# A change to a kernel

A Trainium2 kernel in raw Bass. Each change is traced through the code before it is run; then its result is given, and at the end why.

## The inputs

From the reference program:

~~~python
D_MODEL = 1024
BATCH = 1
SEQ = 256
DEPTH = 2
MLA_HEADS = 8
MLA_NOPE = 64
MLA_ROPE = 32
MLA_QK = MLA_NOPE + MLA_ROPE
MLA_V = 64
MLA_Q_RANK = 384
MLA_KV_RANK = 256
ROPE_BASE = 10000.0
Q_BLOCK = 128
GLA_HEADS = 4
GLA_DK = 64
GLA_DV = 128
GLA_GATE_RANK = 16
GLA_TAU = 16.0
GLA_CHUNK = 64
S5_CH = 512
S5_GROUP = 16
S5_GROUPS = S5_CH // S5_GROUP
S5_STATE = 64
S5_DT_MIN = 0.001
S5_DT_MAX = 0.1
N_BRANCH = 3
BRANCH_W = 512
D_FF = 4 * D_MODEL
EPS = 1e-6
IN_SIZES = (MLA_Q_RANK, MLA_KV_RANK, MLA_ROPE,
            GLA_HEADS * GLA_DK, GLA_HEADS * GLA_DK, GLA_HEADS * GLA_DV, GLA_GATE_RANK, GLA_HEADS * GLA_DV,
            S5_CH,
            N_BRANCH * D_MODEL)
D_IN = sum(IN_SIZES)
DEPTH_2 = 1
HEAD_DIM = 64
HEADS_PER_GROUP = 8
DILATED_GROUPS = ((128, 1), (512, 4), (2048, 16))
N_GROUPS = len(DILATED_GROUPS)
N_ATTN_HEADS = N_GROUPS * HEADS_PER_GROUP
ATTN_W = N_ATTN_HEADS * HEAD_DIM
ATTN_OUT_W = HEADS_PER_GROUP * HEAD_DIM
BLOCK = 128
RMS_EPS = 1e-6
def setup_inputs(seed=0):
    out = dict(first_inputs(seed))
    for name, value in second_inputs(seed + 1).items():
        if name != "x":
            out[name + "_2"] = value
    return out
def setup_inputs(seed=0):
    import zlib
    import numpy as np
    out = dict(_drawn_inputs(seed))
    spreads = {}
    factors = {'mla_q_norm_g': 8.0,
     'mla_kv_norm_g': 8.0,
     'mla_q_head_g': 8.0,
     'mla_k_head_g': 8.0,
     'gla_b_gate': 2.752,
     'gla_out_g': 5.876,
     's5_lam_re': 64.0,
     's5_b_re': 3.423,
     's5_b_im': 3.375,
     's5_c_re': 3.444,
     's5_c_im': 3.448,
     's5_b_glu': 48.772,
     'gate_b': 8.0,
     'rel_bias_table_2': 8.005,
     'b_glu_2': 18.075,
     'b_dw_2': 9.731,
     'b_conv_ln_2': 18.719,
     'b_conv_out_2': 12.407,
     'g_post_ffn_2': 8.524,
     'g_pre_mix_2': 6.216,
     'g_conv_ln_2': 6.663,
     'g_post_mix_2': 7.252}
    for name, (base, spread) in spreads.items():
        noise = np.random.default_rng([zlib.crc32(name.encode()), seed]).standard_normal(out[name].shape)
        drawn = base * np.exp(spread * noise) if base else spread * noise
        out[name] = __import__('jax').numpy.asarray(drawn.astype(out[name].dtype))
    for name, factor in factors.items():
        out[name] = (out[name] * factor).astype(out[name].dtype)
    return out
~~~

## The kernel

This version passes the check below. Parts that the changes do not touch are left out, as marked.

~~~python
import numpy as np
P = 128
T = 256
NT = T // P
DM = 1024
KD = DM // P
DEPTH = 2
HEADS, NOPE, ROPE, VD = 8, 64, 32, 64
QK = NOPE + ROPE
QR, KVR = 384, 256
GH, GDK, GDV, GRANK, CHUNK = 4, 64, 128, 16, 64
S5C, S5G, S5I, S5N = 512, 32, 16, 64
SJ = S5G * S5N // P
# ... lines 14 to 30 left out
SLAB = 1024
RING = 3
ROWS = {}
# ... lines 34 to 39 left out
        ROWS[name] = (at, n)
        at += n
    return at
N_ROWS = _rows()
# ... lines 44 to 106 left out
SPLIT = ("w_in_z", "w_out", "w_ff1", "w_ff2")
# ... lines 108 to 113 left out
def build(nc, A, consts_dram, oneh_dram, where, out_dram, scratch):
# ... lines 115 to 121 left out
    A = dict(A, w_in_z=A["w_in"])
    SLABS = first_slabs()
    NS = len(SLABS)
    SPN = split_counts(SLABS, SPLIT)
    def is_split(slab):
        return slab[0] in SPLIT
    def is_split2(slab):
        return slab[0] in SPLIT2
    I_Z, I_GV, I_UQ, I_UKV, I_GATE = 0, 19, 23, 27, 29
    I_BRB, I_GLU, I_BRA, I_BRC, I_OUT, I_FF = 53, 57, 59, 63, 67, 75
# ... lines 132 to 142 left out
    with ctx:
        def sb(name, shape, dt=f32, c=ctx):
            return c.enter_context(nc.sbuf_tensor(name, shape, dt))
        def sem(name):
            return ctx.enter_context(nc.semaphore(name))
        def sig(name, per, base=0):
            return Signal(sem(name), per, base)
        xt = sb("xt", [P, NT, DM])
# ... lines 151 to 156 left out
        w_hi = [sb(f"w_hi{i}", [P, SLAB], f32r) for i in range(RING)]
        w_lo = [sb(f"w_lo{i}", [P, SLAB], f32r) for i in range(RING)]
        sq = sb("sq", [P, KD, T])
        cst = sb("cst", [P, consts_dram.shape[1]])
# ... lines 161 to 166 stand in the diff
        cols = sb("cols", [P, P])
        def C(name, p0=0, p1=P):
            at, n = where[name]
            return cst[p0:p1, at:at + n]
# ... lines 171 to 184 left out
        nb = sb("nb", [P, 8], c=first)
# ... lines 186 to 215 left out
        ps = ctx.enter_context(nc.psum_tensor("ps", [P, 8 * 512], f32))
        def bank(i):
            return ps[:, 512 * i:512 * i + 512]
        P_DT, P_LR, P_TH, P_TA, P_R, P_FRE, P_FIM, P_X0, P_X1, P_X2, P_N, P_F, P_A, P_SQ = range(14)
# ... lines 220 to 222 left out
        def SP(i):
            return bank(2)[:, SJ * i:SJ * i + SJ]
# ... lines 225 to 228 left out
        PG = [bank(i) for i in range(PG_BANKS)]
        PO = bank(2)
        PY = bank(3)
        PA = [bank(4 + i) for i in range(4)]
        PAall = ps[:, 2048:4096]
        NP = KD // 2
        def piece(x, p):
            return x[:, 2 * p:2 * p + 2, :]
        def tok(x, i):
            return x[:, i // 2, 512 * (i % 2):512 * (i % 2) + 512]
# ... lines 239 to 242 left out
        def ps_piece(p):
            return PAall[:, 2 * T * p:2 * T * p + 2 * T].rearrange("p (a t) -> p a t", t=T)
        def ps_half(k, b):
            at = 2048 * (k - 1) + DM * b
# ... lines 247 to 253 stand in the diff
        evac = sig("evac", NU, 1)
        act_step = sig("act_step", STEPS_ACT)
        dve_step = sig("dve_step", STEPS_DVE)
        consts_in = sig("consts_in", 0)
        x_in = [sig(f"x_in{b}", 0) for b in range(NT)]
        vec_in = sig("vec_in", 16 * (len(ROWS) + 2))
        mat_in = sig("mat_in", 16 * 6)
        vec_T = sig("vec_T", 1)
        cols_ok = sig("cols_ok", 1)
# ... lines 263 to 269 stand in the diff
        ml_ok = sig("ml_ok", NP)
# ... lines 271 to 330 left out
        x_end = sig("x_end", NP, NP)
        stored = sig("stored", 0)
        def up_at(c):
            return I_FF if c == 0 else I_FF + 4 * c - 2
        def down_at(c):
            return I_FF + 4 * c + (4 if c < NCH - 1 else 2)
# ... lines 337 to 345 stand in the diff
        L = DEPTH
        J_GLU, J_Q, J_K, J_V, J_GATE, J_CO, J_AO, J_MO, J_FF = 0, 16, 28, 40, 52, 68, 76, 80, 88
# ... lines 348 to 409 left out
        def col2(name, i=0):
            at = ROWS2[name][0] + i
# ... lines 412 to 418 stand in the diff
            return J_FF + 6 * c + (8 if c < NC2 - 1 else 4)
# ... lines 420 to 424 left out
        def norm_rows(act, A_, l, k, b, ready):
# ... lines 426 to 428 left out
            A_(tok(sqt, 2 * b), tok(xt, 2 * b), ACT.Square, accum_out=c[0]).then_inc(norm_sq.s, 1)
            act.wait_ge(norm_sq.s, norm_sq(l, n + 1))
            A_(c[1], c[0], ACT.Identity, scale=1.0 / DM, bias=C("eps")).then_inc(norm_ln.s, 1)
            act.wait_ge(*ready(2 * b + 1))
            A_(tok(sqt, 2 * b + 1), tok(xt, 2 * b + 1), ACT.Square, accum_out=c[2]).then_inc(norm_sq.s, 1)
            act.wait_ge(norm_sq.s, norm_sq(l, n + 2))
            act.wait_ge(norm_ln.s, norm_ln(l, n + 1))
# ... lines 436 to 446 stand in the diff
                    dve.wait_ge(ht_ps.s, ht_ps(l, j // 2 + 1))
                ins = V.tensor_scalar(hN[:, j, :], ps_h(j), gain_col(gain, j), None, ALU.mult)
                if j % 2:
                    ins.then_inc(hf_ok.s, 1)
        def norm_lo(dve, stt, l, gain_col, gain, at=0):
            for j in range(KD):
                if j % 2 == 0:
                    dve.wait_ge(hh_ok.s, hh_ok(l, at + j // 2 + 1))
                ins = stt(h_lo[:, j, :], ps_h(j), gain_col(gain, j), h_hi[:, j, :],
                          ALU.mult, ALU.subtract)
# ... lines 457 to 467 stand in the diff
            act.wait_ge(hf_ok.s, hf_ok(l, at + p + 1))
            A_(piece(h_hi, p), ps_piece(p), ACT.Copy).then_inc(mh_ok.s, 1)
        def merged(dve, tt, stt, l, first_slab, g, other, at, factor):
            for p in range(NP + 1):
                if p < NP:
                    dve.wait_ge(used.s, used(l, first_slab + p + 1))
# ... lines 474 to 476 left out
                if p:
                    dve.wait_ge(mh_ok.s, mh_ok(l, p))
                    tt(piece(h_lo, p - 1), ps_piece(p - 1), piece(h_hi, p - 1), ALU.subtract).then_inc(ml_ok.s, 1)
        def down(MM, l, w, f, k, first_k, last_k, blocks=(0, 1)):
            by_rows(MM, l, w, f_hi[f], f_lo[f], k, first_k, last_k, ps_tok, blocks)
        def by_rows(MM, l, w, f_h, f_l, k, first_k, last_k, out, blocks=(0, 1)):
# ... lines 483 to 494 stand in the diff
            for k in range(KD - RING):
# ... lines 496 to 503 left out
        def second_vectors(sp):
            for name, (at, n) in ROWS2.items():
                src = A[name + "_2"][0:1].rearrange("o (j p) -> (o j) p", p=P)
                sp.dma_start(rows[at:at + n, :], src).then_inc(vec2_in.s, 16)
# ... lines 508 to 519 left out
        def second_band(sp, part):
            n = 6
            band = bass.AP(scratch.tensor, 384 * n * part, [[1, P], [384, n], [1, 2 * P]])
            sp.dma_start(BB[:, n * part:n * part + n, :], band).then_inc(bb_in.s, 16)
        def sp_second(sp):
# ... lines 525 to 536 stand in the diff
                        spread = bass.AP(A[name].tensor, 0, [[0, P], [1, DM]])
                        sp.dma_start(gp[:, r, :], spread).then_inc(gp_in.s, 16)
                if i == 2:
                    sp.wait_ge(x_end.s, x_end(L, 0))
            for b in range(NT):
                sp.wait_ge(post_ok.s, 4 + 2 * b + 2)
                sp.dma_start(out_dram[0, P * b:P * b + P, :], xt[:, b, :]).then_inc(stored.s, 16)
            sp.wait_ge(stored.s, 16 * NT)
        def pool_second(pool):
            for i in range(N2):
                _, _, kt, _, n = SL2[i]
# ... lines 548 to 556 stand in the diff
            step = [0]
            def link(ins):
                step[0] += 1
                ins.then_inc(step2_a.s, 1)
                act.wait_ge(step2_a.s, step[0])
            def prep(upto):
                while ready[0] < min(upto, N2):
                    i = ready[0]
                    ready[0] += 1
# ... lines 566 to 574 stand in the diff
                for n, (o, i, f, kw) in enumerate(writes):
                    ins = A_(o, i, f, **kw)
                    if n == len(writes) - 1:
                        ins.then_inc(evac.s, 1)
            def rms(src, n, dst, eps="eps"):
                act.preload_act_table_set("natural_log_exp_and_others")
                link(A_(dst, src, ACT.Ln, scale=1.0 / n, bias=C(eps)))
                return A_(dst, dst, ACT.Exp, scale=-0.5)
            def pre_norm(k):
# ... lines 584 to 591 stand in the diff
                    if j % 2:
                        ins.then_inc(hh_ok.s, 1)
            def post_norm(k, slab):
                act.preload_act_table_set("natural_log_exp_and_others")
                for b in range(NT):
                    if b == 0:
                        act.wait_ge(tm_out.s, tm_out(L, 3 * k - 1))
                    else:
                        act.wait_ge(used.s, used(L, slab + 1))
                    c = slice(16 + b, 17 + b)
                    link(A_(sqt[:, b, :], ps_half(k, b), ACT.Square, accum_out=nt[:, c]))
                    link(A_(nt[:, c], nt[:, c], ACT.Ln, scale=1.0 / DM, bias=C("eps4" if k == 1 else "eps")))
# ... lines 604 to 613 stand in the diff
                    act.wait_ge(glu_ok.s, j - 1)
                evacuate(V_GLU + j, J_GLU + 2 * j + 1, [
                    (fr[:, j % 2, 0, :], b[:, 0, :], ACT.Identity, dict(bias=col2("b_glu", j))),
                    (fr[:, j % 2, 1, :], b[:, 1, :], ACT.Tanh, dict(scale=0.5, bias=nb2[:, j:j + 1]))])
            for r, (V0, J0, dst) in enumerate(((V_Q, J_Q, q2), (V_K, J_K, k2))):
                for u in range(6):
                    src = PG[(V0 + u) % 3].rearrange("p (n c) -> p n c", c=P)
# ... lines 621 to 629 left out
            A_(rs[:, T:2 * T], PY[:, 0:T], ACT.Copy, scale=1.0 / DM).then_inc(mu_ok.s, 1)
# ... lines 631 to 638 left out
            def take_pair(pr):
                act.wait_ge(pv2_ps.s, pr + 1)
                A_(o2[:, pr, :].rearrange("p (n c) -> p n c", c=P), o2_ps(pr), ACT.Copy).then_inc(o2_ok.s, 1)
            exps(0)
            act.wait_ge(ln_ps.s, 1)
            rms(PY[:, 0:T], DM, rs[:, 0:T], "eps_ln").then_inc(ln_rs.s, 1)
            for n in range(16):
# ... lines 646 to 649 left out
                A_(PT2[n % 2][:, 0:w], ps[:, PT_AT:PT_AT + w], ACT.Copy).then_inc(pt2_ok.s, 1)
# ... lines 651 to 656 left out
                if n in (2, 3):
                    for j in range(4 * (n - 2), 4 * (n - 2) + 4):
                        A_(sq[:, j, :], CA[:, j, :], ACT.Tanh, scale=0.5, bias=nb2[:, 8 + j:9 + j]).then_inc(lnt_ok.s, 1)
# ... lines 660 to 672 left out
            for p in range(NP):
                merged_hi(act, A_, L, NP, p)
                prep(J_MO + p + 1)
# ... lines 676 to 682 stand in the diff
                u = V_FF + 2 * c
                th, gt, up_ = ffb[c % 2]
                evacuate(u, up2_at(c) + 1, [(gt, pair(u % 3), ACT.Copy, {}),
# ... lines 686 to 689 left out
        def dve_second(dve):
            V = nc.vector
            step = [0]
            def link(ins):
                step[0] += 1
                ins.then_inc(step2_d.s, 1)
                dve.wait_ge(step2_d.s, step[0])
# ... lines 697 to 700 left out
            def post_norm(k):
                for i in range(4):
# ... lines 703 to 706 left out
                    stt(y, y, nt[:, 16 + b:17 + b], gp[:, k - 1, 512 * (i % 2):512 * (i % 2) + 512],
                        ALU.mult, ALU.mult).then_inc(post_pr.s, 1)
# ... lines 709 to 716 stand in the diff
                dve.wait_ge(evac.s, evac(L, V_GLU + j + 1))
                stt(Up[:, j, CONVW - 1:], fr[:, j % 2, 1, :], 1.0, fr[:, j % 2, 0, :], ALU.add, ALU.mult)\
# ... lines 719 to 781 left out
            dve.wait_ge(evac.s, evac(L, V_CO + 4))
            stt(gc, gc, 1.0, hN[:, :, :], ALU.add, ALU.mult).then_inc(co_ok.s, 1)
            dve.wait_ge(co_ok.s, 1)
# ... lines 785 to 792 stand in the diff
                dve.wait_ge(evac.s, evac(L, V_FF + 2 * c + 2))
                if c >= 2:
                    dve.wait_ge(used.s, used(L, down2_at(c - 2) + 2))
# ... lines 796 to 798 left out
                stt(f_lo[c % 2][:, :, :], gt, 0.5, f_hi[c % 2][:, :, :], ALU.mult, ALU.subtract).then_inc(ff2_ok.s, 1)
            post_norm(2)
        def pe_second(pe):
            MM = nc.tensor.matmul
            ones = C("ones")
            def split_mm(out, w, x, first_k, last_k, skip=False):
                MM(out, w[0], x[0], start=first_k, stop=False, skip_group_check=skip)
                MM(out, w[0], x[1], start=False, stop=False, skip_group_check=skip)
# ... lines 807 to 813 stand in the diff
            def product32(i, out, c0, x, fresh=None):
                w, _ = weights(i)
                kt = SL2[i][2]
                for k in range(kt):
                    if fresh is not None and k % 2 == 0:
                        pe.wait_ge(hf_ok.s, hf_ok(L, NP * fresh + k // 2 + 1))
                    last = MM(out, w[:, k, c0:c0 + P], x[:, k, :], start=k == 0, stop=k == kt - 1)
                return last
            def free(u):
                pe.wait_ge(evac.s, evac(L, max(u - PG_BANKS + 1, 0)))
            def product(i, out, c0, x_hi, x_lo, fresh=None):
                wh, wl = weights(i)
                kt = SL2[i][2]
                for k in range(kt):
                    if fresh is not None and k % 2 == 0:
                        pe.wait_ge(hl_ok.s, hl_ok(L, NP * fresh + k // 2 + 1))
# ... lines 830 to 832 left out
            def token_major(out, w, half):
                for b in range(NT):
                    tb = slice(P * b, P * b + P)
                    for k in range(4):
                        x, first_k = 4 * half + k, half == 0 and k == 0 and b == 0
# ... lines 838 to 846 left out
            def tiles(J0, V0, lo, hi):
                for t in range(lo, hi):
# ... lines 849 to 856 left out
                    last.then_inc(used.s, 1)
# ... lines 858 to 925 left out
            def up(c):
                for s in range(2):
                    u = V_FF + 2 * c + s
                    free(u)
                    for m in range(2):
                        product(up2_at(c) + 2 * s + m, pair(u % 3)[:, m, :], 0, h_hi, h_lo,
                                fresh=None if c or s or m else 1).then_inc(used.s, 1)
# ... lines 933 to 947 left out
        def _(sp):
            sp.wait_ge(rows_zero.s, 1)
            sp.dma_start(cst[:, :], consts_dram).then_inc(consts_in.s, 16)
            for b in range(NT):
                sp.dma_start(xt[:, b, :], A["x"][0, P * b:P * b + P, :]).then_inc(x_in[b].s, 16)
            for l in range(DEPTH):
                one = slice(l, l + 1)
                def vectors(v):
                    one = slice(v, v + 1)
                    for name, (at, n) in ROWS.items():
                        src = A[name][one]
                        if name.startswith("s5_lam"):
                            src = src.rearrange("o (j g) n -> (o j) (g n)", g=2)
                        elif name == "s5_d":
                            src = src.rearrange("o (q g) i -> (o q) (g i)", q=4)
                        elif "head_g" in name:
                            pass
                        else:
                            src = src.rearrange("o (j p) -> (o j) p", p=P)
                        sp.dma_start(rows[at:at + n, 0:src.shape[1]], src).then_inc(vec_in.s, 16)
# ... lines 968 to 970 left out
                def load(i):
                    w, r0, kt, c0, n = SLABS[i]
                    src = A[w][one, r0:r0 + kt * P, c0:c0 + n].rearrange("o (k p) n -> (o p) k n", p=P)
# ... lines 974 to 981 stand in the diff
                        for r, name in enumerate(("s5_b_re", "s5_b_im")):
                            for g in range(2):
                                mat = A[name][one].rearrange("o (j g) n i -> (o g) n j i", g=2)[g]
                                sp.dma_start(Bn[64 * g:64 * g + 64, r, :, :], mat).then_inc(mat_in.s, 16)
# ... lines 986 to 992 stand in the diff
                        vectors(0)
                    if i == I_FF + 6:
# ... lines 995 to 1012 left out
        def _(pool):
            for l in range(DEPTH):
                for i in range(NS):
                    _, _, kt, _, n = SLABS[i]
# ... lines 1017 to 1025 stand in the diff
        def _(act):
            step = [0]
            def link(ins, l):
                step[0] += 1
                ins.then_inc(act_step.s, 1)
                act.wait_ge(act_step.s, act_step(l, step[0]))
# ... lines 1032 to 1034 left out
            for l in range(DEPTH):
                step[0] = 0
                ready = [0]
                def prep(upto):
                    while ready[0] < min(upto, NS):
                        i = ready[0]
                        ready[0] += 1
# ... lines 1042 to 1050 stand in the diff
                    act.wait_ge(used.s, used(l, last + 1))
                    for n, (o, i, f, kw) in enumerate(writes):
# ... lines 1053 to 1060 stand in the diff
                        if j % 2:
# ... lines 1062 to 1074 stand in the diff
                        wr = [(Z[:, Z_KPE - 1, :], PG[u % PGF][:, 0:T], ACT.Copy, {}),
                              (Z[0:QK, Z_KPE, :], PG[u % PGF][0:QK, T:2 * T], ACT.Copy, {})]
# ... lines 1077 to 1102 left out
                    if u == 7:
# ... lines 1104 to 1106 left out
                        A_(PA[0], PA[0], ACT.Exp, scale=-0.5).then_inc(lat_rs.s, 1)
# ... lines 1108 to 1110 left out
                for r, dst in enumerate((BT, CT)):
                    act.wait_ge(bc_ps.s, bc_ps(l, r + 1))
                    src = ps[:, 2048:3072]
                    A_(dst[:, :, :, :].rearrange("p r q n -> p (r q n)"), src, ACT.Copy).then_inc(bc_T.s, 1)
# ... lines 1115 to 1194 left out
                def take_pair(pr):
                    act.wait_ge(pv_ps.s, pv_ps(l, pr + 1))
                    A_(o[:, pr, :], PO[:, 0:T], ACT.Copy).then_inc(o_pair.s, 1)
                exps(0)
                for n in range(8):
# ... lines 1200 to 1207 left out
                    A_(PTs[n % 2][:, 0:w], PA[3][:, 0:w], ACT.Copy).then_inc(pt_ok.s, 1)
                    if n == 0:
                        act.wait_ge(evac.s, evac(l, gate_use(5) + 1))
                        A_(G[:, KD:KD + 4, :], G[:, KD:KD + 4, :], ACT.Tanh, scale=0.5).then_inc(gates_t.s, 1)
# ... lines 1212 to 1223 left out
                for p in range(NP):
                    merged_hi(act, A_, l, NP, p)
                    prep(I_OUT + p + 1)
# ... lines 1227 to 1234 stand in the diff
                    evacuate(U_FF + c, up_at(c) + 1,
                             [(fr[:, c % 2, :, :], pair((U_FF + c) % PGF), ACT.Relu, {})])
                prep(NS)
# ... lines 1238 to 1240 left out
        def _(dve):
# ... lines 1242 to 1244 left out
            def link(ins):
                step[0] += 1
                ins.then_inc(dve_step.s, 1)
                dve.wait_ge(dve_step.s, dve_step(lay[0], step[0]))
# ... lines 1249 to 1258 left out
            for l in range(DEPTH):
                step[0] = 0
                lay[0] = l
# ... lines 1262 to 1281 stand in the diff
                lim = cols[:, ROWS["s5_lam_im"][0]:ROWS["s5_lam_im"][0] + SJ]
                link(V.tensor_scalar(SS(S_LRE), cols[:, a:a + SJ], -1e-4, None, ALU.min))
                mul(SP(P_LR), SS(S_LRE), SP(P_DT))
# ... lines 1285 to 1436 left out
                for n in (1, 2):
                    src = d1 if n == 1 else d0[:, 1, :, :]
# ... lines 1439 to 1470 left out
                def maxima(n):
# ... lines 1472 to 1475 left out
                    diag = s2[:, :, w - P:w]
# ... lines 1477 to 1511 left out
                for p in range(NP):
                    dve.wait_ge(used.s, used(l, I_BRB + p + 1))
# ... lines 1514 to 1517 left out
                for p in range(NP):
                    dve.wait_ge(used.s, used(l, I_BRA + p + 1))
# ... lines 1520 to 1524 left out
                for i in range(4):
                    if i < 3:
                        dve.wait_ge(tm_out.s, tm_out(l, i + 1))
# ... lines 1528 to 1535 stand in the diff
                    dve.wait_ge(evac.s, evac(l, U_FF + c + 1))
                    if c >= 2:
                        dve.wait_ge(used.s, used(l, down_at(c - 2) + 2))
# ... lines 1539 to 1541 left out
                    if l == DEPTH - 1 and c == C_TAB:
                        dve.wait_ge(brow_ps.s, 1)
                        V.tensor_copy(brow, PY[0:24, 0:384]).then_inc(brow_ok.s, 1)
                    if l == DEPTH - 1 and c == C_TAB + 1:
                        dve.wait_ge(cols2_ps.s, 1)
                        V.tensor_copy(cols[:, 0:N_ROWS2], PY[:, 256:256 + N_ROWS2]).then_inc(cols2_ok.s, 1)
                        V.tensor_copy(wc[:, :, :].rearrange("p j k -> p (j k)"), PY[:, 0:KD * CONVW]).then_inc(cols2_ok.s, 1)
                        dve.wait_ge(cols2_ok.s, 2)
                        a = ROWS2["b_glu"][0] + KD
                        V.tensor_scalar(nb2[:, 0:8], cols[:, a:a + 8], 0.5, None, ALU.mult).then_inc(cols2_ok.s, 1)
                        a = ROWS2["b_conv_ln"][0]
                        V.tensor_scalar(nb2[:, 8:16], cols[:, a:a + 8], 0.5, None, ALU.mult).then_inc(cols2_ok.s, 1)
                for i in range(4):
                    if i < 3:
                        dve.wait_ge(tm_out.s, tm_out(l, 3 + i + 1))
                    else:
                        dve.wait_ge(used.s, used(l, NS))
                    tt(tok(xt, i), ps_tok(i), tok(xt, i), ALU.add).then_inc(x_end.s, 1)
# ... lines 1560 to 1562 left out
        def _(pe):
            MM = nc.tensor.matmul
            def split_mm(out, w, x, first_k, last_k, skip=False):
                a = MM(out, w[0], x[0], start=first_k, stop=False, skip_group_check=skip)
                MM(out, w[0], x[1], start=False, stop=False, skip_group_check=skip)
# ... lines 1568 to 1579 stand in the diff
                        pe.wait_ge(hf_ok.s, hf_ok(l, NP * fresh + k // 2 + 1))
                    last = MM(out, w[:, k, c0:c0 + n], x[:, x0 + k, :], start=k == 0, stop=k == kt - 1)
                return last
# ... lines 1583 to 1589 stand in the diff
                        pe.wait_ge(hl_ok.s, hl_ok(l, NP * fresh + k // 2 + 1))
                    last = split_mm(out, (wh[:, k, c0:c0 + n], wl[:, k, c0:c0 + n]),
                                    (x_hi[:, x0 + k, :], x_lo[:, x0 + k, :]), k == 0, k == kt - 1)
                return last
            def token_major(out, w, half):
                for b in range(NT):
                    tb = slice(P * b, P * b + P)
                    for k in range(4):
                        x, first_k = 4 * half + k, half == 0 and k == 0 and b == 0
# ... lines 1599 to 1604 left out
            for l in range(DEPTH):
# ... lines 1606 to 1610 left out
                def gates(lo, hi):
                    for i in range(lo, hi):
# ... lines 1613 to 1616 left out
                        product32(l, I_GATE + i, pair(u % PGF)[:, i % 2, :], 0, P, hN).then_inc(used.s, 1)
# ... lines 1618 to 1620 left out
                nc.tensor.transpose(PY[:, 0:N_ROWS], rows[0:N_ROWS, :], C("ident", 0, N_ROWS)[:, 0:N_ROWS])
                nc.tensor.transpose(PY[:, P:P + SJ], dtr[:, 2:2 + P], C("ident", 0, SJ)[:, 0:SJ])\
                    .then_inc(vec_T.s, 1)
                x_to_h(pe, l, 0, 1)
                for t, (c0, n) in enumerate(Z_COLS):
# ... lines 1626 to 1630 left out
                    product(l, i, out, 0, n, h_hi, h_lo, fresh=None if t else 0).then_inc(used.s, 1)
# ... lines 1632 to 1675 left out
                def outputs(h):
                    g, j0 = h // 2, 2 * (h % 2)
                    WA, WB, WC, WD = W4[h % 2]
# ... lines 1679 to 1681 left out
                    terms = ((0, WB), (1, WC))
# ... lines 1683 to 1708 left out
                for s in range(2):
# ... lines 1710 to 1719 left out
                    for b in range(NT):
                        tb = slice(P * b, P * b + P)
# ... lines 1722 to 1739 left out
                        last = nc.tensor.transpose(PO[:, c:c + P], e3[:, t, P * b:P * b + P], C("ident"))
# ... lines 1741 to 1856 left out
                for s in range(2):
# ... lines 1858 to 1862 left out
                    last.then_inc(used.s, 1)
# ... lines 1864 to 1871 left out
                def up(c):
                    for m in range(2):
# ... lines 1874 to 1877 left out
                        product(l, i, pair((U_FF + c) % PGF)[:, m, :], 0, P, h_hi, h_lo,
                                fresh=None if c or m else 1).then_inc(used.s, 1)
                up(0)
                for c in range(NCH):
                    if l == DEPTH - 1 and c == C_TAB:
                        pe.wait_ge(tab_in.s, 16 * 8)
                        MM(PY[0:24, 0:384], tabl, oneh, start=True, stop=True).then_inc(brow_ps.s, 1)
                    if l == DEPTH - 1 and c == C_TAB + 1:
# ... lines 1886 to 1890 left out
                        nc.tensor.transpose(PY[:, 256:256 + N_ROWS2], rows[0:N_ROWS2, :],
                                            C("ident", 0, N_ROWS2)[:, 0:N_ROWS2]).then_inc(cols2_ps.s, 1)
# ... lines 1893 to 1895 left out
                    for blocks in (((0, 1),) if c < NCH - 1 else ((0,), (1,))):
                        for k in range(2):
# ... lines 1898 to 1904 stand in the diff
ROWS2 = {}
# ... lines 1906 to 1952 left out
def kernel(**inputs):
# ... lines 1954 to 1962 left out
    for name in _INS + _INS2:
        a = _np.ascontiguousarray(inputs[name])
        arrays[f"in_{name}_dram"] = a
        A[name] = nc.dram_tensor(f"in_{name}_dram", a.shape, _mybir.dt.from_np(a.dtype), kind="ExternalInput").ap()
# ... lines 1967 to 1973 left out
~~~

## The check

Each version is built for the chip and then run in the instruction-level simulator with its race detector on. The run must end, and the outputs must be finite and agree with the reference within bounds. A version can fail by a data race, a semaphore race, a deadlock, NaN or inf, wrong values, a read of memory that it has not written, or a refusal by the build. The simulator fills memory that was never written with NaN and refuses most reads of bytes that still belong to an earlier tile.

## Change 1, to the kernel above

~~~diff
--- before.py
+++ after.py
@@ -161,6 +161,7 @@
         raw = [sb(f"raw{i}", [P, SLAB]) for i in range(RING)]
         rs = sb("rs", [P, 2 * T])
         nt = sb("nt", [P, 20])
+        diag = [rs[:, P * b:P * b + P] for b in range(NT)]
         sqt = sq[:, :, :].rearrange("p a t -> p (a t)").rearrange("p (b n) -> p b n", b=NT)
         fr = sb("fr", [P, 2, 2, T])
         rows = sb("rows", [P, P])
@@ -247,7 +248,11 @@
             return ps[:, at:at + DM]
         def ps_h(j):
             return PAall[:, T * j:T * j + T]
-        loaded = [sig(f"loaded{i}", 16 * len(range(i, NS, RING))) for i in range(RING)]
+        loaded = [sem(f"loaded{i}") for i in range(RING)]
+        def load_sem(l, i):
+            return loaded[(NS * l + i) % RING]
+        def load_count(l, i):
+            return 16 * ((NS * l + i) // RING + 1)
         hi_done = sig("hi_done", SPN[NS])
         lo_done = sig("lo_done", SPN[NS], 1)
         used = sig("used", NS, 1)
@@ -263,7 +268,7 @@
         norm_sq = sig("norm_sq", 8)
         norm_ln = sig("norm_ln", 8)
         norm_rs = sig("norm_rs", 4)
-        xs_ok = sig("xs_ok", 8)
+        dg_ok = sig("dg_ok", 4)
         ht_ps = sig("ht_ps", 2 * NP)
         tm_out = sig("tm_out", 6)
         mh_ok = sig("mh_ok", NP)
@@ -337,9 +342,9 @@
         def col(name, i=0, p0=0, p1=P):
             at = ROWS[name][0] + i
             return cols[p0:p1, at:at + 1]
-        def slab_w(i, part):
+        def slab_w(l, i, part):
             w, r0, kt, c0, n = SLABS[i]
-            return part[i % RING][:, 0:kt * n].rearrange("p (k n) -> p k n", k=kt)
+            return part[(NS * l + i) % RING][:, 0:kt * n].rearrange("p (k n) -> p k n", k=kt)
         SL2 = second_slabs()
         N2 = len(SL2)
         SPN2 = split_counts(SL2, SPLIT2)
@@ -412,7 +417,7 @@
             return cols[:, at:at + 1]
         def slab2(i, part):
             w, r0, kt, c0, n = SL2[i]
-            return part[i % RING][:, 0:kt * n].rearrange("p (k n) -> p k n", k=kt)
+            return part[(NS * L + i) % RING][:, 0:kt * n].rearrange("p (k n) -> p k n", k=kt)
         def up2_at(c):
             return J_FF if c == 0 else J_FF + 6 * c - 2
         def down2_at(c):
@@ -436,11 +441,8 @@
             A_(c[3], c[2], ACT.Ln, scale=1.0 / DM, bias=c[1]).then_inc(norm_ln.s, 1)
             act.wait_ge(norm_ln.s, norm_ln(l, n + 2))
             A_(c[3], c[3], ACT.Exp, scale=-0.5).then_inc(norm_rs.s, 1)
-        def norm_scale(dve, V, l, k, b):
-            c = 4 * (2 * k + b) + 3
-            dve.wait_ge(norm_rs.s, norm_rs(l, 2 * k + b + 1))
-            for i in (2 * b, 2 * b + 1):
-                V.tensor_scalar(tok(sqt, i), tok(xt, i), nt[:, c:c + 1], None, ALU.mult).then_inc(xs_ok.s, 1)
+            act.wait_ge(norm_rs.s, norm_rs(l, 2 * k + b + 1))
+            A_(diag[b], C("ident"), ACT.Copy, scale=c[3]).then_inc(dg_ok.s, 1)
         def norm_h(dve, V, l, gain_col, gain):
             for j in range(KD):
                 if j % 2 == 0:
@@ -457,11 +459,12 @@
                 if j % 2:
                     ins.then_inc(hl_ok.s, 1)
         def x_to_h(pe, l, k, b):
+            pe.wait_ge(dg_ok.s, dg_ok(l, 2 * k + b + 1))
             for j in range(KD):
-                if j % 4 == 0:
-                    pe.wait_ge(xs_ok.s, xs_ok(l, 4 * k + 2 * b + j // 4 + 1))
-                last = nc.tensor.transpose(PAall[:, T * j + P * b:T * j + P * b + P], sqt[:, b, P * j:P * j + P],
-                                           C("ident"))
+                if k == 0 and l and b == 0 and j == 4:
+                    pe.wait_ge(x_end.s, x_end(l, 0))
+                last = nc.tensor.matmul(PAall[:, T * j + P * b:T * j + P * b + P], xt[:, b, P * j:P * j + P],
+                                        diag[b], start=True, stop=True)
                 if b == 1 and j % 2:
                     last.then_inc(ht_ps.s, 1)
         def merged_hi(act, A_, l, at, p):
@@ -483,12 +486,15 @@
             wh, wl = (x[:, 0, :] for x in w)
             for b in blocks:
                 tb = slice(P * b, P * b + P)
-                for x, y, n in ((f_h, wh, 0), (f_h, wl, 1), (f_l, wh, 2)):
-                    for h in range(2):
-                        last = MM(out(2 * b + h), x[:, k, tb], y[:, 512 * h:512 * h + 512],
-                                  start=first_k and n == 0, stop=last_k and n == 2, skip_group_check=True)
-                        if last_k and n == 2 and 2 * b + h < 3:
-                            last.then_inc(tm_out.s, 1)
+                terms = ((f_h, wh, 0), (f_h, wl, 1), (f_l, wh, 2))
+                order = [(t, h) for t in terms for h in range(2)]
+                if last_k:
+                    order = [(t, h) for h in range(2) for t in terms]
+                for (x, y, n), h in order:
+                    last = MM(out(2 * b + h), x[:, k, tb], y[:, 512 * h:512 * h + 512],
+                              start=first_k and n == 0, stop=last_k and n == 2, skip_group_check=True)
+                    if last_k and n == 2 and 2 * b + h < 3:
+                        last.then_inc(tm_out.s, 1)
             if NT - 1 in blocks:
                 last.then_inc(used.s, 1)
         def projection(pe, MM, l, weights):
@@ -525,12 +531,14 @@
             for i in range(N2):
                 w, r0, kt, c0, n = SL2[i]
                 j = i - RING
-                if j < 0 or is_split2(SL2[j]):
-                    sp.wait_ge(lo_done.s, lo_done(L, SPN2[max(j + 1, 0)]))
+                if j < 0:
+                    sp.wait_ge(lo_done.s, lo_done(L - 1, SPN[NS + j + 1]))
+                elif is_split2(SL2[j]):
+                    sp.wait_ge(lo_done.s, lo_done(L, SPN2[j + 1]))
                 else:
                     sp.wait_ge(used.s, used(L, j + 1))
                 src = A[w + "_2"][0, r0:r0 + kt * P, c0:c0 + n].rearrange("(k p) n -> p k n", p=P)
-                sp.dma_start(slab2(i, raw), src).then_inc(loaded[i % RING].s, 16)
+                sp.dma_start(slab2(i, raw), src).then_inc(load_sem(L, i), 16)
                 if i == J_CO:
                     sp.wait_ge(conv_ok.s, 1)
                     for r, name in enumerate(("g_post_mix_2", "g_post_ffn_2")):
@@ -548,9 +556,9 @@
                 if not is_split2(SL2[i]):
                     continue
                 pool.wait_ge(hi_done.s, hi_done(L, SPN2[i + 1]))
-                pool.wait_ge(used.s, used(L, max(i - RING + 1, 0)))
-                nc.gpsimd.tensor_tensor(out=w_lo[i % RING][:, 0:kt * n], in0=raw[i % RING][:, 0:kt * n],
-                                        in1=w_hi[i % RING][:, 0:kt * n], op=ALU.subtract).then_inc(lo_done.s, 1)
+                pool.wait_ge(used.s, used(L, i - RING + 1))
+                nc.gpsimd.tensor_tensor(out=w_lo[(NS * L + i) % RING][:, 0:kt * n], in0=raw[(NS * L + i) % RING][:, 0:kt * n],
+                                        in1=w_hi[(NS * L + i) % RING][:, 0:kt * n], op=ALU.subtract).then_inc(lo_done.s, 1)
         def act_second(act):
             A_ = nc.scalar.activation
             ready = [0]
@@ -566,9 +574,9 @@
                     if not is_split2(SL2[i]):
                         continue
                     _, _, kt, _, n = SL2[i]
-                    act.wait_ge(loaded[i % RING].s, loaded[i % RING](L, 16 * (i // RING + 1)))
-                    act.wait_ge(used.s, used(L, max(i - RING + 1, 0)))
-                    A_(w_hi[i % RING][:, 0:kt * n], raw[i % RING][:, 0:kt * n], ACT.Copy).then_inc(hi_done.s, 1)
+                    act.wait_ge(load_sem(L, i), load_count(L, i))
+                    act.wait_ge(used.s, used(L, i - RING + 1))
+                    A_(w_hi[(NS * L + i) % RING][:, 0:kt * n], raw[(NS * L + i) % RING][:, 0:kt * n], ACT.Copy).then_inc(hi_done.s, 1)
             def evacuate(u, last, writes):
                 prep(last + RING)
                 act.wait_ge(used.s, used(L, last + 1))
@@ -584,8 +592,10 @@
                 for b in range(NT):
                     norm_rows(act, A_, L, k - 1, b,
                               lambda i: (x_end.s, x_end(L, i + 1 - NP)) if k == 1 else (post_ok.s, i + 1))
-            def h_rounded(k, gain):
+            def h_rounded(k, gain, upto):
                 for j in range(KD):
+                    if j == 4:
+                        prep(upto)
                     if j % 2 == 0:
                         act.wait_ge(ht_ps.s, ht_ps(L, NP * k + j // 2 + 1))
                     ins = A_(h_hi[:, j, :], ps_h(j), ACT.Copy, scale=col2(gain, j))
@@ -604,10 +614,10 @@
                     A_(nt[:, c], nt[:, c], ACT.Exp, scale=-0.5).then_inc(post_rs.s, 1)
                     if b == 0:
                         prep(slab + 3)
+            prep(1)
             pre_norm(1)
             act.wait_ge(cols2_ok.s, 4)
-            prep(2)
-            h_rounded(0, "g_pre_mix")
+            h_rounded(0, "g_pre_mix", 2)
             for j in range(KD):
                 b = pair((V_GLU + j) % 3)
                 if j >= 2:
@@ -676,7 +686,7 @@
             prep(J_FF)
             post_norm(1, J_FF - 1)
             pre_norm(2)
-            h_rounded(1, "g_pre_ffn")
+            h_rounded(1, "g_pre_ffn", J_FF + 3)
             for c in range(NC2):
                 if c >= 2:
                     act.wait_ge(ff2_ok.s, c - 1)
@@ -709,8 +719,6 @@
                     dve.wait_ge(post_pr.s, 4 * (k - 1) + i + 1)
                     tt(tok(xt, i), tok(xt, i), y, ALU.add).then_inc(post_ok.s, 1)
             dve.wait_ge(cols2_ok.s, 4)
-            norm_scale(dve, V, L, 0, 0)
-            norm_scale(dve, V, L, 0, 1)
             norm_lo(dve, stt, L, col2, "g_pre_mix")
             link(V.memset(Up[:, :, 0:CONVW - 1], 0.0))
             def glu(j):
@@ -785,8 +793,6 @@
             merged(dve, tt, stt, L, J_AO, g, gc, 0, 1.0)
             dve.wait_ge(gp_in.s, 32)
             post_norm(1)
-            norm_scale(dve, V, L, 1, 0)
-            norm_scale(dve, V, L, 1, 1)
             norm_lo(dve, stt, L, col2, "g_pre_ffn", NP)
             for c in range(NC2):
                 th, gt, up_ = ffb[c % 2]
@@ -807,7 +813,7 @@
                 return MM(out, w[1], x[0], start=False, stop=last_k, skip_group_check=skip)
             def weights(i):
                 if not is_split2(SL2[i]):
-                    pe.wait_ge(loaded[i % RING].s, loaded[i % RING](L, 16 * (i // RING + 1)))
+                    pe.wait_ge(load_sem(L, i), load_count(L, i))
                     return slab2(i, raw), None
                 pe.wait_ge(lo_done.s, lo_done(L, SPN2[i + 1]))
                 return slab2(i, w_hi), slab2(i, w_lo)
@@ -974,8 +980,10 @@
                     if i == 2:
                         sp.wait_ge(x_end.s, x_end(l, 0))
                     j = i - RING
-                    if j < 0 or is_split(SLABS[j]):
-                        sp.wait_ge(lo_done.s, lo_done(l, SPN[max(j + 1, 0)]))
+                    if j < 0:
+                        sp.wait_ge(lo_done.s, lo_done(l - 1, SPN[NS + j + 1]) if l else 1)
+                    elif is_split(SLABS[j]):
+                        sp.wait_ge(lo_done.s, lo_done(l, SPN[j + 1]))
                     else:
                         sp.wait_ge(used.s, used(l, j + 1))
                     if i == 4:
@@ -986,7 +994,7 @@
                         for r, name in enumerate(("s5_c_re", "s5_c_im")):
                             mat = A[name][one].rearrange("o (q g) i n -> (o g i) q n", q=4)
                             sp.dma_start(Cn[:, r, :, :], mat).then_inc(mat_in.s, 16)
-                    sp.dma_start(slab_w(i, raw), src).then_inc(loaded[i % RING].s, 16)
+                    sp.dma_start(slab_w(l, i, raw), src).then_inc(load_sem(l, i), 16)
                 for i in range(NS):
                     load(i)
                     if i == 1 and l == 0:
@@ -1017,9 +1025,9 @@
                     if not is_split(SLABS[i]):
                         continue
                     pool.wait_ge(hi_done.s, hi_done(l, SPN[i + 1]))
-                    pool.wait_ge(used.s, used(l, max(i - RING + 1, 0)))
-                    nc.gpsimd.tensor_tensor(out=w_lo[i % RING][:, 0:kt * n], in0=raw[i % RING][:, 0:kt * n],
-                                            in1=w_hi[i % RING][:, 0:kt * n], op=ALU.subtract)\
+                    pool.wait_ge(used.s, used(l, i - RING + 1 if l else max(i - RING + 1, 0)))
+                    nc.gpsimd.tensor_tensor(out=w_lo[(NS * l + i) % RING][:, 0:kt * n], in0=raw[(NS * l + i) % RING][:, 0:kt * n],
+                                            in1=w_hi[(NS * l + i) % RING][:, 0:kt * n], op=ALU.subtract)\
                       .then_inc(lo_done.s, 1)
             pool_second(pool)
         @block.scalar
@@ -1042,9 +1050,9 @@
                         if not is_split(SLABS[i]):
                             continue
                         _, _, kt, _, n = SLABS[i]
-                        act.wait_ge(loaded[i % RING].s, loaded[i % RING](l, 16 * (i // RING + 1)))
-                        act.wait_ge(used.s, used(l, max(i - RING + 1, 0)))
-                        A_(w_hi[i % RING][:, 0:kt * n], raw[i % RING][:, 0:kt * n], ACT.Copy)\
+                        act.wait_ge(load_sem(l, i), load_count(l, i))
+                        act.wait_ge(used.s, used(l, i - RING + 1 if l else max(i - RING + 1, 0)))
+                        A_(w_hi[(NS * l + i) % RING][:, 0:kt * n], raw[(NS * l + i) % RING][:, 0:kt * n], ACT.Copy)\
                             .then_inc(hi_done.s, 1)
                 def evacuate(u, last, writes):
                     prep(last + RING)
@@ -1053,8 +1061,10 @@
                         ins = A_(o, i, f, **kw)
                         if n == len(writes) - 1:
                             ins.then_inc(evac.s, 1)
-                def h_rounded(k, gain):
+                def h_rounded(k, gain, upto):
                     for j in range(KD):
+                        if j == 4:
+                            prep(upto)
                         if j % 2 == 0:
                             act.wait_ge(ht_ps.s, ht_ps(l, NP * k + j // 2 + 1))
                         ins = A_(h_hi[:, j, :], ps_h(j), ACT.Copy, scale=col(gain, j))
@@ -1062,13 +1072,13 @@
                             ins.then_inc(hh_ok.s, 1)
                 def x_ready(i):
                     return (x_end.s, x_end(l, i + 1 - NP)) if l else (x_in[i // 2].s, 16)
+                prep(1)
                 norm_rows(act, A_, l, 0, 0, x_ready)
                 act.wait_ge(vec_in.s, vec_in(l, vec_in.per))
                 A_(dtr[:, 0:2], dtr[:, 0:2], ACT.Exp).then_inc(dt_row.s, 1)
                 norm_rows(act, A_, l, 0, 1, x_ready)
-                prep(2)
                 act.wait_ge(cols_ok.s, cols_ok(l, 1))
-                h_rounded(0, "norm1_g")
+                h_rounded(0, "norm1_g", 2)
                 for u in range(10):
                     n = 2 if u < 9 else 1
                     if u == Z_KPE // 2:
@@ -1227,8 +1237,8 @@
                 prep(I_FF)
                 for b in range(NT):
                     norm_rows(act, A_, l, 1, b, lambda i: (x_mid.s, x_mid(l, i + 1)))
-                    prep(I_FF + 2)
-                h_rounded(1, "norm2_g")
+                    prep(I_FF + 1)
+                h_rounded(1, "norm2_g", I_FF + 2)
                 for c in range(NCH):
                     if c >= 2:
                         act.wait_ge(ff_sq.s, ff_sq(l, c - 1))
@@ -1262,20 +1272,19 @@
                 mul = lambda o, a, b: link(tt(o, a, b, ALU.mult))
                 add = lambda o, a, b: link(tt(o, a, b, ALU.add))
                 sub = lambda o, a, b: link(tt(o, a, b, ALU.subtract))
-                norm_scale(dve, V, l, 0, 0)
                 dve.wait_ge(dt_row.s, dt_row(l, 1))
                 V.tensor_copy(dtr[:, 2:2 + P].rearrange("j (g n) -> j g n", g=2),
                               dtr[:, 0:2].unsqueeze(2).to_broadcast([SJ, 2, 64])).then_inc(dt_b.s, 1)
                 dve.wait_ge(vec_T.s, vec_T(l, 1))
-                link(V.tensor_copy(cols[:, 0:N_ROWS], PY[:, 0:N_ROWS]))
-                link(V.tensor_copy(SP(P_DT), PY[:, P:P + SJ]))
+                V.tensor_copy(cols[:, 0:N_ROWS], PY[:, 0:N_ROWS]).then_inc(cols_ok.s, 1)
+                V.tensor_copy(SP(P_DT), PY[:, P:P + SJ])
                 a = ROWS["gate_b"][0]
-                link(V.tensor_scalar(cols[:, N_ROWS:N_ROWS + 24], cols[:, a:a + 24], 0.5, None, ALU.mult))
-                link(V.tensor_scalar(nb[:, 0:2], cols[:, ROWS["gla_b_gate"][0]:ROWS["gla_b_gate"][0] + 2],
-                                     -1.0, None, ALU.mult))
-                V.tensor_scalar(nb[:, 2:6], cols[:, ROWS["s5_b_glu"][0]:ROWS["s5_b_glu"][0] + 4],
-                                0.5, None, ALU.mult).then_inc(cols_ok.s, 1)
-                norm_scale(dve, V, l, 0, 1)
+                V.tensor_scalar(cols[:, N_ROWS:N_ROWS + 24], PY[:, a:a + 24], 0.5, None, ALU.mult)
+                V.tensor_scalar(nb[:, 0:2], PY[:, ROWS["gla_b_gate"][0]:ROWS["gla_b_gate"][0] + 2],
+                                -1.0, None, ALU.mult)
+                link(V.tensor_scalar(nb[:, 2:6], PY[:, ROWS["s5_b_glu"][0]:ROWS["s5_b_glu"][0] + 4],
+                                     0.5, None, ALU.mult))
+                dve.wait_ge(cols_ok.s, cols_ok(l, 1))
                 norm_lo(dve, stt, l, col, "norm1_g")
                 norm_h(dve, V, l, col, "norm1_g")
                 a = ROWS["s5_lam_re"][0]
@@ -1528,8 +1537,6 @@
                     else:
                         dve.wait_ge(used.s, used(l, I_OUT + KD))
                     stt(tok(xt, i), ps_out(i), 0.5, tok(xt, i), ALU.mult, ALU.add).then_inc(x_mid.s, 1)
-                norm_scale(dve, V, l, 1, 0)
-                norm_scale(dve, V, l, 1, 1)
                 norm_lo(dve, stt, l, col, "norm2_g", NP)
                 for c in range(NCH):
                     f = fr[:, c % 2, :, :]
@@ -1568,12 +1575,12 @@
                 return MM(out, w[1], x[0], start=False, stop=last_k, skip_group_check=skip)
             def weights(l, i):
                 if not is_split(SLABS[i]):
-                    pe.wait_ge(loaded[i % RING].s, loaded[i % RING](l, 16 * (i // RING + 1)))
-                    return slab_w(i, raw), None
+                    pe.wait_ge(load_sem(l, i), load_count(l, i))
+                    return slab_w(l, i, raw), None
                 pe.wait_ge(lo_done.s, lo_done(l, SPN[i + 1]))
-                return slab_w(i, w_hi), slab_w(i, w_lo)
+                return slab_w(l, i, w_hi), slab_w(l, i, w_lo)
             def product32(l, i, out, c0, n, x, x0=0, fresh=None):
-                w = slab_w(i, raw)
+                w = slab_w(l, i, raw)
                 kt = SLABS[i][2]
                 for k in range(kt):
                     if fresh is not None and k % 2 == 0:
@@ -1583,7 +1590,7 @@
             def free(l, u):
                 pe.wait_ge(evac.s, evac(l, max(u - PGF + 1, 0)))
             def product(l, i, out, c0, n, x_hi, x_lo, x0=0, fresh=None):
-                wh, wl = slab_w(i, w_hi), slab_w(i, w_lo)
+                wh, wl = slab_w(l, i, w_hi), slab_w(l, i, w_lo)
                 kt = SLABS[i][2]
                 for k in range(kt):
                     if fresh is not None and k % 2 == 0:
@@ -1898,7 +1905,7 @@
                             down(MM, l, weights(l, down_at(c) + k), c % 2, k, c == 0 and k == 0,
                                  c == NCH - 1 and k == 1, blocks)
             pe_second(pe)
-STEPS_ACT, STEPS_DVE = 5, 212
+STEPS_ACT, STEPS_DVE = 5, 209
 TWO_PI = (6.28125, 0.0019350051879882812, 3.019915981956753e-07)
 HD2, ATTN_W, CONVW, FFN2 = 64, 1536, 31, 2816
 EPS_LN = 1e-5
~~~

### Trace

1. The diff, in order.
- `diag` names `rs[:, 0:128]` and `rs[:, 128:256]`.
- `loaded` becomes plain semaphores, with `load_sem` and `load_count` on a global index `NS*l+i`.
- `xs_ok` becomes `dg_ok`, 4 per layer.
- `slab_w` and `slab2` index the ring globally.
- `norm_scale` goes; ACT writes a scaled identity.
- `x_to_h` becomes a matmul of `xt` with `diag[b]`, with an `x_end` wait at j = 4.
- `by_rows` changes the order of its last k.
- SP, pool and ACT waits for the first slabs of a layer reach into the previous layer.
- `prep` calls move, partly into `h_rounded`.
- DVE vector setup reads PY and has fewer links; `STEPS_DVE` is 209.

2. New operands. The ACT write is `A_(diag[b], C("ident"), ACT.Copy, scale=c[3])`: SBUF in, SBUF out, with a per-partition scale, the form `h_rounded` uses with its gain column. `c[3]` is finished by the preceding `norm_rs` increment, and ACT waits `norm_rs(l, 2*k+b+1)`. ACT used `C("eps")` before this, and the same constants tile holds `ident`. The Trainium skill's TensorEngine page gives `lhsT.T @ rhs`; with lhsT = xt block [token, feature] and rhs = diag(scale), out[f, t] = x[t, f]·scale[t]. That is the scaled transpose.

3. Does the new `diag` meet another user of rs? The printed writers of `rs` are the second block's `rs[:, T:2*T]` and `rs[:, 0:T]`, both on ACT after `h_rounded(0)`, which waits `ht_ps`, raised by the b = 1 matmuls. For k = 1, `pre_norm(2)` follows `post_norm(1)`, whose product depends on the finished layer norm. Any first-block use of `rs` other than `diag` would stand in lines not printed. On the printed lines it closes.

4. Does PE read `xt` safely? b = 0 needs `dg_ok(l, 2k+1)`, after `norm_rows` waited for both halves of that token block through `x_in`, `x_end`, `x_mid` or `post_ok`. The order passes through ACT. A later write of `xt` by DVE follows `tm_out` or `used`, issued by PE after these matmuls; the skill says matmuls complete in program order. Closed.

5. PSUM banks at a layer boundary. For l = 1, k = 0, b = 0, `norm_rows` needs only x_end of pieces 0 and 1. DVE may still read pieces 2 and 3. Output j sits at `2048 + 256*j`: j 0,1 in bank 4, j 2,3 in bank 5, j 4,5 in bank 6, j 6,7 in bank 7. Can PE hit bank 6 while DVE reads it? At j = 4 PE waits `x_end(l, 0)`, which is all four pieces. Token pieces are 512 wide, one bank each in the PA region (`ps_tok` itself is not printed). Closed.

6. The same question for k = 1, which has no extra wait. Formerly DVE order put `norm_scale` after every x_mid write. Now PE may write banks 4–7 while DVE reads `ps_out(2)` and `ps_out(3)`. The body of `ps_out` is left out; in the second block `ps_half(1, b)` is 0 + 1024·b, banks 0–3, apart from PAall. The following up products target the low banks, but wait `hl_ok` with fresh = 1, and DVE raises it after all x_mid or post_norm work. No collision on the printed lines.

7. PSUM flags: each x_to_h matmul has start and stop. `first_mm` clears bits of the bank and not its data, so the other pieces of the bank stay. Nothing is accumulating there then.

8. `by_rows`, last k: order h=0 terms 0,1,2, then h=1 terms 0,1,2. With blocks (0,1), `tm_out` rises after pieces 0, 1 and 2; the last matmul is piece 3 and raises `used`. Start still occurs only at n == 0 per bank. Each accumulation is unchanged; piece 0 merely ends sooner while PE moves to another bank.

9. Ring arithmetic. J: I_FF = 75, `down_at` gives the last slab 138 for 16 chunks, so NS = 139, and 139 mod 3 = 1. Load (1,0) has global 139, slot 1, count 16·47; the previous user is global 136, slot 1, count 16·46. SP waits `lo_done(0, SPN[137])`, covering slab 136. i = 2: SPN[139], slab 138. The last slabs are w_ff2, split. ACT and pool for i = 0 wait `used(1, -2)`, 137 slabs used, again through 136. Middle trip i = 50: j = 47, same slot. Second block: global 278, slot 2, previous 275 = slab 136 of layer 1; `lo_done(L-1, SPN[137])`. At l = 0 the literal 1 equals the base. Each new DMA on a `loaded` semaphore follows consumption of its predecessor, so two fills never share a count.

10. Could a moved `prep` deadlock? `prep(1)` at l = 1 needs load (1,0), freed by pool, and 136 used; ACT's `prep(NS)` has already given every hi part, so nothing needs the blocked ACT. `prep(2)` at j = 4 needs slab 137 used, before the x_end already required. `prep(J_FF+3)` needs `used(L, J_FF)`, met by `post_norm`'s `used(L, slab+1)`. `prep(I_FF+2)` needs `used(l, I_FF-1)`, already met by the x_mid path. No cycle.

11. DVE setup. Links fall from 4 to 1: 212 − 3 = 209, matching. `cols_ok` now rises before the gate halves and `nb` are written. Can ACT read those early? ACT's first use after `h_rounded` follows `evacuate`, waiting `used`; PE's first product waits `hl_ok`; DVE raises it in `norm_lo`, after the link's wait on the last `nb` write, and DVE is strict FIFO. The gain read by ACT and DVE itself follows `cols_ok`. PY reuse by PE comes after those products too. The removed `norm_rs` wait is carried by `dt_row`, which ACT raises after `norm_rows(l,0,0)`; `norm_lo` carries the other through `hh_ok`.

12. Weighing: no certain fault stands. The riskiest access is PE's early write into PAall while DVE finishes x_end, closed by `pe.wait_ge(x_end.s, x_end(l, 0))` at j = 4. The residual doubt is `ps_out` and any other first-block `rs` user in unprinted lines. The forecast is that the version passes.

Verdict before the run: it passes the check (chance of passing: 83 in 100).

### Result

The version passed the check. It also gave the right result on a Trainium2 chip.

## Why change 1 passed

A near version failed with a data race:

~~~text
PsumBankConflict: PSUM bank conflict (core 0): PE WRITE(ps) and the earlier DVE READ(ps) both use PSUM bank 6, partitions 0-31, and nothing orders them: the earlier instruction is DVE instruction #470 and engine PE is only synchronized with DVE instructions through #469.
Prior Instruction I-4914 : DVE TensorTensor wait:S[tm_out]>=6 out=[dt.float32@xt_set+1024:[[2048, 128], [1, 512]]] in=[dt.float32@ps_set+3072:[[4096, 128], [1, 512]], dt.float32@xt_set+1024:[[2048, 128], [1, 512]]] op=AluOpType.add  update:S[x_end]++1
[cut]
~~~

From that version to this one:

~~~diff
--- before.py
+++ after.py
@@ -462,4 +462,6 @@
             pe.wait_ge(dg_ok.s, dg_ok(l, 2 * k + b + 1))
             for j in range(KD):
+                if k == 0 and l and b == 0 and j == 4:
+                    pe.wait_ge(x_end.s, x_end(l, 0))
                 last = nc.tensor.matmul(PAall[:, T * j + P * b:T * j + P * b + P], xt[:, b, P * j:P * j + P],
                                         diag[b], start=True, stop=True)
~~~

The place most likely to break is the first norm of a layer after the first. For b = 0, `norm_rows` waits only for x_end of pieces 0 and 1, so `dg_ok` can free PE while DVE still adds pieces 2 and 3 from PSUM. `x_to_h` writes column `2048 + 256*j`: j = 0 to 3 fall in banks 4 and 5, already read, and j = 4 to 7 in banks 6 and 7. `pe.wait_ge(x_end.s, x_end(l, 0))` at j = 4 holds PE for all four pieces. The `xs_ok` waits used to do this: DVE issued `norm_scale` after its adds.

The near version lacks those two lines. Its message names the pair: PE's write and DVE instruction #470, which waits `tm_out` >= 6, reads ps+3072 (3072/512 = bank 6) and adds into xt+1024, which is piece 2. PE was synchronized through #469, which fits piece 1, whose x_end reaches PE through ACT and `dg_ok`.

The rule comes from the message and from the Trainium skill's PSUM page: two engines must be ordered on one bank and quadrant. That page says the chip raises an error and does not arbitrate. The near version on a chip: not run.

The trace in hindsight. Step 5 decided it: it placed j = 4 in bank 6, saw that ACT covers only pieces 0 and 1, and found the `x_end` wait. Recounted, 139 mod 3 = 1, counts 16·47 and 16·46, `used(1, -2)` = 137 slabs, 278 in slot 2 and 212 − 3 = 209 all stand.

Steps 3, 5 and 6 rested on left-out lines (any other first-block use of `rs`, `ps_tok`, `ps_out`), and the 16 chunks of step 9 are not printed. The message shows piece 2 at ps+3072, which bears out step 5. The simulator pass settles the doubts about `rs` and `ps_out` for the check; the chip run gave right results.

To carry over. When a change moves work off an engine whose program order also protected PSUM reads, list which pieces the new signal covers and check every bank the released matmuls write against the reads still outstanding.
